# A change to a kernel

A Trainium2 kernel in raw Bass. Each change is traced through the code before it is run; then its result is given, and at the end why.

## The inputs

From the reference program:

~~~python
D_MODEL = 2048
BATCH = 1
SEQ = 256
DEPTH = 2
N_HEADS = 32
HEAD_DIM = 64
SWA_KV_HEADS = 4
SWA_WINDOW = 128
Q_BLOCK = 128
NSA_KV_HEADS = 4
CMP_LEN = 32
CMP_STRIDE = 16
CMP_HIDDEN = 512
SEL_LEN = 64
SEL_TOPK = 16
NSA_WINDOW = 512
D_FF = 5632
CONV_WIDTH = 3
RMS_EPS = 1e-6
MASK_VALUE = -1e30
FORCE_VALUE = 1e30
N_MIXERS = 2
N_SWA_LAYERS = (DEPTH + 1) // 2
N_NSA_LAYERS = DEPTH // 2
SWA_IN = N_HEADS * HEAD_DIM + 2 * SWA_KV_HEADS * HEAD_DIM
NSA_IN = N_HEADS * HEAD_DIM + 6 * NSA_KV_HEADS * HEAD_DIM + 3 * N_HEADS
F32 = jnp.float32
kernel_name = 'hybrid_swa_sink_nsa_convffn'
_drawn_inputs = setup_inputs
def setup_inputs(seed: int = 0) -> dict:
    key = jax.random.key(seed)
    ks = iter(jax.random.split(key, 32))
    def rnd(shape, scale):
        return jax.random.normal(next(ks), shape, jnp.float32) * scale
    HD = N_HEADS * HEAD_DIM
    return {
        'x': rnd((BATCH, SEQ, D_MODEL), 1.0),
        'norm_g': 1.0 + rnd((DEPTH, 4, D_MODEL), 0.02),
        'swa_w_in': rnd((N_SWA_LAYERS, D_MODEL, SWA_IN), D_MODEL ** -0.5),
        'swa_b_in': rnd((N_SWA_LAYERS, SWA_IN), 0.02),
        'swa_sinks': rnd((N_SWA_LAYERS, N_HEADS), 0.5),
        'swa_w_o': rnd((N_SWA_LAYERS, HD, D_MODEL), HD ** -0.5),
        'swa_b_o': rnd((N_SWA_LAYERS, D_MODEL), 0.02),
        'nsa_w_in': rnd((N_NSA_LAYERS, D_MODEL, NSA_IN), D_MODEL ** -0.5),
        'nsa_cmp_pe': rnd((N_NSA_LAYERS, 2, CMP_LEN, HEAD_DIM), 0.1),
        'nsa_cmp_w1': rnd((N_NSA_LAYERS, 2, CMP_LEN * HEAD_DIM, CMP_HIDDEN), (CMP_LEN * HEAD_DIM) ** -0.5),
        'nsa_cmp_b1': rnd((N_NSA_LAYERS, 2, CMP_HIDDEN), 0.02),
        'nsa_cmp_w2': rnd((N_NSA_LAYERS, 2, CMP_HIDDEN, HEAD_DIM), CMP_HIDDEN ** -0.5),
        'nsa_cmp_b2': rnd((N_NSA_LAYERS, 2, HEAD_DIM), 0.02),
        'nsa_w_o': rnd((N_NSA_LAYERS, HD, D_MODEL), HD ** -0.5),
        'ffn_w_gate': rnd((DEPTH, D_MODEL, D_FF), D_MODEL ** -0.5),
        'ffn_w_up': rnd((DEPTH, D_MODEL, D_FF), D_MODEL ** -0.5),
        'ffn_conv_w': rnd((DEPTH, CONV_WIDTH, D_FF), CONV_WIDTH ** -0.5),
        'ffn_conv_b': rnd((DEPTH, D_FF), 0.02),
        'ffn_w_down': rnd((DEPTH, D_FF, D_MODEL), D_FF ** -0.5),
    }
def setup_inputs(seed=0):
    import zlib
    import numpy as np
    out = dict(_drawn_inputs(seed))
    spreads = {}
    factors = {'nsa_cmp_b1': 6.862, 'nsa_cmp_b2': 4.131, 'ffn_conv_b': 3.557}
    for name, (base, spread) in spreads.items():
        noise = np.random.default_rng([zlib.crc32(name.encode()), seed]).standard_normal(out[name].shape)
        drawn = base * np.exp(spread * noise) if base else spread * noise
        out[name] = jnp.asarray(drawn.astype(out[name].dtype))
    for name, factor in factors.items():
        out[name] = (out[name] * factor).astype(out[name].dtype)
    return out
~~~

## The kernel

This version passes the check below. Parts that the changes do not touch are left out, as marked.

~~~python
from contextlib import ExitStack
import numpy as np
import concourse.bass as bass
from concourse import mybir
F32 = mybir.dt.float32
F32R = mybir.dt.float32r
ALU = mybir.AluOpType
ACT = mybir.ActivationFunctionType
P = 128
S = 256
D = 2048
F = 5632
HD = 64
NH = 32
GROUPS = 4
HPG = NH // GROUPS
KT = D // P
FT = F // P
UNIT = 512
# ... lines 20 to 23 left out
RING = 4
# ... lines 25 to 31 left out
FAR = 1e30
NO_KEY = 1e20
CAUSAL = S // 2 * 3
TT = S // P
NP = 16
KV0, Q0, O0, FF0, DN0 = 0, 1, 5, 9, 31
KC1, KS1, KW1, WK1, WV1, Q1, O1, FF1, DN1 = 35, 36, 37, 38, 39, 40, 44, 48, 70
UNITS = 74
# ... lines 40 to 42 left out
MIXED += [(Q1, c) for c in range(8)]
TURNED_SUMS = 2
X_BANKS = 3
BLOCKS = 16
LAG = 2
FIRST_SLOT = 3
COMPRESSED, COMPRESSED_TURNED = -1, -2
LAST_SLOT = 47
PAIR_ORDER = [(0, c) for c in range(5)] + [(1, 0), (0, 5)] + [(1, c) for c in range(1, 6)] + [(0, 6), (0, 7), (1, 6), (1, 7)]
IDLE_PRODUCTS = (4, 3)
BLOCK_SPLITS = (8, 10, 12, 14)
FIRST_PRODUCTS = 10
OUT_PARTS = [(0, 4, 2), (4, 8, 4), (8, 12, 6), (12, 14, 7), (14, 15, 8), (15, 16, 9)]
def first_chunk(u):
    longer = min(max(u - DN0, 0), 4) + min(max(u - DN1, 0), 4)
    return CH * u + (CHF - CH) * longer
CHUNKS = first_chunk(UNITS)
MIXED_AT = first_chunk(KS1)
def used_up(u, c=CH - 1):
# ... lines 62 to 64 left out
def end_of(u):
    return first_chunk(u) + 14 if u in (O0, O1) else first_chunk(u + 1)
def halves_before(u):
    without = [b for base in (O0, DN0, O1, DN1) for b in range(base, base + 4)]
# ... lines 69 to 79 left out
def pair_steps():
    per, slots = len(attention_pairs(0)), CH * UT
    last = (GROUPS - 1) * per
    final = 2 * (per + LAG + 1) - 1
    at = [[[] for _ in range(slots)] for _ in range(GROUPS - 1)] + [[[] for _ in range(LAST_SLOT + 1)]]
    for k in range(2 * (GROUPS * per + LAG + 1)):
        m, h = divmod(k, 2)
        if m < last:
            slot = FIRST_SLOT + k * slots // (2 * per)
        else:
            slot = (GROUPS - 1) * slots + FIRST_SLOT + (k - 2 * last) * (LAST_SLOT - FIRST_SLOT) // final
# ... lines 91 to 93 left out
def block_steps():
# ... lines 95 to 97 left out
    scored = [(0, 2, 4, 6)] * 12 + [(0, 1, 3, 4)] * 4 + [(0, 2, 4, 6)] * 2
# ... lines 99 to 104 left out
    for b in range(BLOCKS + 2):
# ... lines 106 to 110 left out
        for k in range(4):
            put(scoring, at[b] + scored[b][k], (b, k))
# ... lines 113 to 127 left out
def build_program(nc, x, gains, stream, b_in, b_o, sinks, conv, pe, b1, w2, b2k, b2v, w_gates, out):
    with ExitStack() as ctx:
        def sb(name, shape, dt=F32, c=ctx):
# ... lines 131 to 133 left out
        sets = [ctx.enter_context(nc.psum_tensor(f"set{i}", [P, UT, 512], F32)) for i in range(2)]
        ps_scores = [[sets[1][:, 0, :], sets[1][:, 1, :]], [sets[0][:, 2, :], sets[0][:, 3, :]]]
# ... lines 136 to 144 left out
        with ExitStack() as c:
            turned = sb("turned", [2, 2, CAUSAL], F32, c)
# ... lines 147 to 189 left out
        with ExitStack() as c:
# ... lines 191 to 199 left out
            with ExitStack() as c2:
                qg = sb("qg", [UT, S], F32, c2)
# ... lines 202 to 209 left out
            with ExitStack() as c2:
                scored = sb("scored", [2, 2, CAUSAL], F32, c2)
            sb("hold_kv", [8 * S], F32, c)
            k_dup = sb("k_dup", [2, GROUPS, S], F32, c)
# ... lines 214 to 224 left out
            bias = sb("bias", [HPG, CAUSAL], F32, c)
# ... lines 226 to 239 left out
            with ExitStack() as c2:
                cmp_h = sb("cmp_h", [2, UT, GROUPS * NC], F32, c2)
                w2k_sb = sb("w2k_sb", [UT, P], F32, c2)
                w2v_sb = sb("w2v_sb", [UT, HD], F32, c2)
            with ExitStack() as c2:
                vc_g = sb("vc_g", [2, UT, 2, HD], F32R, c2)
# ... lines 246 to 272 left out
        scores_ready, scores_read, exp_ready = sem("scores_ready"), sem("scores_read"), sem("exp_ready")
# ... lines 274 to 287 left out
        cmp_scored, cmp_copied = sem("cmp_scored"), sem("cmp_copied")
# ... lines 289 to 296 left out
        def items_before(layer, g=0):
# ... lines 298 to 306 left out
        def group_pair(layer, m):
            return divmod(m, len(attention_pairs(layer)))
        def pair_heads(layer, m):
            return attention_pairs(layer)[group_pair(layer, m)[1]]
        def pair_item(layer, m):
            return attention_items(layer)[pair_heads(layer, m)[0]]
        def item(layer, m, h):
            g, n = group_pair(layer, m)
            return items_before(layer, g) + attention_pairs(layer)[n][h]
        def items_through(layer, m):
            return item(layer, m, -1) + 1
        def scaled_item(layer, m, h):
            g, n = group_pair(layer, m)
            return item(layer, m, h) if layer == 0 else item(layer, m, h) - (g + 1)
        def bias_made(layer, g, i, kind):
            if layer == 0:
                return HPG * g + i + 1
            before = bias_before(layer) + (HPG + 1) * g
            if g == 0:
                return before + (HPG + 1 if kind == "cmp" else i + 1)
            return before + (1 if kind == "cmp" else i + 2)
        def q_banks(u):
            return [2, 3] if u in (Q0 + 1, Q0 + 3, KW1, Q1) else [0, 1]
        def score_set(layer, g, n):
            return 0 if layer == 0 or g == GROUPS - 1 else n
        PAIRS = [GROUPS * len(attention_pairs(layer)) for layer in range(2)]
        def set_of(u):
            if u in (KV0, KC1):
                return 1
            if Q0 <= u <= O0 or KS1 <= u <= O1:
                return 0
            base = next(b for b in (DN1, FF1, O1, DN0, FF0, O0) if u >= b)
            return (u - base) % 2
        def before_in_set(u):
# ... lines 341 to 346 left out
        def _(sp):
            consts = [(conv_sb[:], conv), (b_in_sb[:], b_in), (sinks_sb[:], sinks.partition_broadcast(P)), (b1_sb[:], b1),
                      (b2v_sb[0:1, :], b2v)]
            for h in range(2):
                half_p = slice(h * HD, (h + 1) * HD)
# ... lines 352 to 377 left out
            def fetch_outputs(o):
                for n, (k, c) in enumerate(PAIR_ORDER):
# ... lines 380 to 382 left out
            fetch_run(2 * RING, first_chunk(O0))
            fetch_outputs(O0)
            fetch_run(first_chunk(O0 + 2), MIXED_AT)
            for n, (u, c) in enumerate(MIXED):
# ... lines 387 to 397 left out
        def _(pool):
# ... lines 399 to 405 left out
            nc.gpsimd.tensor_tensor(fold[:], ident[:, 0:HD], ident[:, HD:P], ALU.add).then_inc(filled, 1)
# ... lines 407 to 412 left out
            def causal(t, window):
                step(nc.gpsimd.affine_select(out=t[:, 0:P], in_=t[:, 0:P], compare_op=ALU.is_ge, fill=FAR,
                                             base=0, pattern=[[-1, P]], channel_multiplier=1))
                last = nc.gpsimd.affine_select(out=t[:, P:], in_=t[:, P:], compare_op=ALU.is_ge, fill=FAR,
                                               base=P, pattern=[[-1, S]], channel_multiplier=1)
                if window:
                    step(last)
                    last = nc.gpsimd.affine_select(out=t[:, P:], in_=t[:, P:], compare_op=ALU.is_ge, fill=FAR,
                                                   base=WINDOW - 1 - P, pattern=[[1, S]], channel_multiplier=-1)
                return last
            def bias_tables(layer):
# ... lines 424 to 427 left out
                for i in range(HPG):
                    slope = float(np.exp2(np.float32(-8.0 * (i + 1) / NH)))
                    step(nc.gpsimd.tensor_scalar(bias[:, i, :], dist[:], slope, 1.0, ALU.mult, ALU.mult))
                    causal(bias[:, i, :], layer == 0).then_inc(bias_ready, 1)
# ... lines 432 to 464 left out
            for layer in range(2):
                if layer == 1:
                    pool.wait_ge(chunk_used, first_chunk(KC1))
                    nc.gpsimd.memset(blocks[0][:, :, :, GROUPS * NC:HD].bitcast(F32), 0.0).then_inc(pads_ready, 1)
                    nc.gpsimd.memset(blocks[1][:, :, :, GROUPS * NC:HD].bitcast(F32), 0.0).then_inc(pads_ready, 1)
# ... lines 470 to 476 left out
                def normalize(m):
# ... lines 478 to 485 left out
                    for h, s in enumerate(pair_heads(layer, m)):
                        i, kind = attention_items(layer)[s]
                        if kind == "swa":
                            e = probs[:, b % 2, n, h, :]
                            nc.gpsimd.tensor_tensor(e[:, P:S], e[:, P:S], e[:, S:CAUSAL], ALU.add).then_inc(rows_merged, 1)
# ... lines 491 to 507 left out
                def next_bias(m):
# ... lines 509 to 511 left out
                    for h, s in enumerate(pair_heads(layer, m)):
# ... lines 513 to 515 left out
                        pool.wait_ge(scores_read, item(layer, m, h) + 1)
# ... lines 517 to 536 left out
        def _(pe):
            mm = nc.tensor.matmul
            def chunk(c, last_c, g, slot, u, rhs, width, kt0, at, tile_before=None, spread=0, low_ready=0):
                w = width
                for j in range(CK):
                    first, final = c == 0 and j == 0, c == last_c and j == CK - 1
                    r = rhs(kt0 + j)
                    def high(t):
                        cols = slice(j * UNIT + t * P, j * UNIT + (t + 1) * P)
                        return mm(sets[set_of(u)][:, t, 0:2 * w], whi[:, slot, cols], r, start=first, stop=final)
                    def low(t):
                        cols = slice(j * UNIT + t * P, j * UNIT + (t + 1) * P)
                        return mm(sets[set_of(u)][:, t, w:2 * w], wlo[:, slot, cols], r[:, 0:w], start=False, stop=False)
                    if first and low_ready:
                        pe.wait_ge(lo_ready, g + 1)
                        for t in range(UT):
                            if t >= CK and set_of(u) == 0:
                                pe.wait_ge(evacuated, UT * (u - 1) + CK * (t - 1))
                            elif at is not None:
                                pe.wait_ge(evacuated, at + t)
                            mm(sets[set_of(u)][:, t, 0:w], whi[:, slot, t * P:(t + 1) * P], r[:, 0:w], start=True, stop=False)
                            low(t)
                        pe.wait_ge(h_half, low_ready)
                        for t in range(UT):
                            mm(sets[set_of(u)][:, t, w:2 * w], whi[:, slot, t * P:(t + 1) * P], r[:, w:2 * w], start=False,
# ... lines 562 to 576 left out
                    for t in range(UT + 1):
# ... lines 578 to 586 left out
                        if final:
                            if t < UT:
                                low(t)
                            if t > 0:
                                last = high(t - 1)
                        else:
                            if t < UT:
                                high(t)
                            if t > 0:
                                last = low(t - 1)
                last.then_inc(chunk_used, 1)
            def unit(u, source, lp=None, width=S, waits=None, tile_before=None, after_chunk=None, spread=0, low_ready=0):
# ... lines 599 to 602 left out
                for c in range(n):
# ... lines 604 to 606 left out
                    chunk(c, n - 1, more_g + g0, g0 % RING, u, lambda kt: source[:, kt, :], width, CK * c, at,
# ... lines 608 to 610 left out
            def token_chunk(u, k, source, c, g, tile_before=None):
                n = CHF if source is hid else CH
# ... lines 613 to 616 left out
                for m, (j, t, i) in enumerate(turns):
                    kt = CK * c + j
                    cols = slice(j * UNIT, (j + 1) * UNIT)
# ... lines 620 to 625 left out
                    part = slice(S * (i == 2) + t * P, S * (i == 2) + (t + 1) * P)
                    w = wlo if i == 1 else whi
                    final = kt == CK * n - 1 and i == 2
                    ins = mm(sets[0][:, CK * (k % 2) + t, :], source[:, kt, part], w[:, g % RING, cols],
# ... lines 630 to 633 left out
            def token_unit(u, k, source, waits=None):
                for c in range(CHF if source is hid else CH):
                    if waits:
                        waits(c)
                    token_chunk(u, k, source, c, first_chunk(u) + c)
            def output_pair(u, waits, before):
                for n, (k, c) in enumerate(PAIR_ORDER):
                    if (u, k, c) == (O1, 1, 0):
                        pe.wait_ge(scores_read, items_before(1, GROUPS - 1))
                    waits(c)
                    token_chunk(u + k, k, os_, c, first_chunk(u) + n,
                                (lambda tile, n=n: before(n * UT + tile)) if n * UT <= LAST_SLOT else None)
            def turn_x(n, c):
                if n == 0:
                    pe.wait_ge(x_in[c], 16)
                    if c >= X_BANKS:
                        pe.wait_ge(x_copied, c - X_BANKS + 1)
                elif n < 4 and c == 0:
                    keep_busy(0)
                    pe.wait_ge(x_half, TT * (n - 1) + 1)
                else:
                    pe.wait_ge(x_ready, CH * (n - 1) + c + 1 - (TURNED_SUMS if n == 4 else 0))
                if n == 4 and c >= UT:
                    pe.wait_ge(out_ready, c - UT + 1)
                for kt in range(CK):
                    for t in range(TT):
                        if c == 0 and 1 <= n < 4:
                            if kt == 0 and t == 1:
                                ins.then_inc(x_half_turned, 1)
                                keep_busy(1)
# ... lines 664 to 675 left out
            def h_waits(n):
                def waits(c):
# ... lines 678 to 684 left out
                    elif c + 1 < CH:
# ... lines 686 to 694 left out
            def keep_busy(k):
                for _ in range(IDLE_PRODUCTS[k]):
                    mm(sets[1][:, UT - 1, 0:P], ones[:], ident[:], start=True, stop=True)
            def warm_up():
                for _ in range(FIRST_PRODUCTS):
                    mm(sets[1][:, UT - 1, 0:P], ones[:], ones[:], start=True, stop=True)
            def spread_r(n):
# ... lines 702 to 706 left out
                mm(norm_banks[n][:, UT - 1, 0:S], ones[:], diag[:].rearrange("p a b -> p (a b)"), start=True,
                   stop=True).then_inc(r_spread, 1)
            def q_chunk(u, c, g, banks, tile_before=None):
                slot = g % RING
                for j in range(CK):
# ... lines 712 to 717 left out
                    for n, (t, i) in enumerate(turns):
# ... lines 719 to 731 left out
                        cols = slice(j * UNIT + t * P, j * UNIT + (t + 1) * P)
                        w = (wlo if i == 2 else whi)[:, slot, cols]
                        ins = mm(sets[0][:, banks[t // 2], (t % 2) * S:(t % 2 + 1) * S], w, r[:, S:2 * S] if i == 1 else r[:, 0:S],
# ... lines 735 to 745 left out
            def attention(layer, host):
# ... lines 747 to 752 left out
                def scores(m, n):
                    i, kind = pair_item(layer, m)
                    g = group_pair(layer, m)[0]
                    if kind == "cmp" and m >= 1:
                        pe.wait_ge(scores_read, item(layer, m - 1, 0))
                    elif m >= 1 and (n == 0 or g == GROUPS - 1):
                        pe.wait_ge(scores_read, item(layer, m, 0))
                    if m == 0:
                        pe.wait_ge(k_dup_ready, 1 if layer == 0 else 5)
                    if kind == "cmp":
                        for p in range(HPG // 2):
                            pe.wait_ge(evacuated, UT * (q0 + g) + p + 1)
                            ins = mm(ps_scores[0][1][p * 2 * NP:(p + 1) * 2 * NP, 0:S], kc_all[:, g * 2 * NP:(g + 1) * 2 * NP],
                                     qg[:, p, :], start=True, stop=True)
                        ins.then_inc(cmp_scored, 1)
                        return
                    if kind == "swa":
                        pe.wait_ge(evacuated, UT * (q0 + g) + i // 2 + 1)
                    which = 1 if kind == "win" else 0
                    heads = [slice(h * HD, (h + 1) * HD) for h in range(2)]
                    for h, hp in enumerate(heads):
                        mm(ps_scores[score_set(layer, g, n)][h][:, P:CAUSAL], qg[hp, i // 2, P:S], k_dup[hp, which, g, :], start=True, stop=True)
                    for h, hp in enumerate(heads):
                        mm(ps_scores[score_set(layer, g, n)][h][:, 0:P], qg[hp, i // 2, 0:P], k_dup[hp, which, g, 0:P], start=True,
                           stop=True).then_inc(scores_ready, 1)
                def turn_scores(g):
                    pe.wait_ge(cmp_copied, g + 1)
                    for t in range(TT):
                        ins = nc.tensor.transpose(ps_scores[0][0][:, t * P:(t + 1) * P], scored_c[:, t * P:(t + 1) * P], ident[:])
                    ins.then_inc(scores_ready, 1)
                def turn(m, h):
                    s = item(layer, m, h)
                    if s >= 1:
                        pe.wait_ge(turned_copied, s)
                    if pair_item(layer, m)[1] == "cmp":
                        pe.wait_ge(cmp_probs, group_pair(layer, m)[0] + 1)
# ... lines 789 to 798 left out
                def outputs(m, n):
                    i, kind = pair_item(layer, m)
                    g = group_pair(layer, m)[0]
# ... lines 802 to 806 left out
                    def compressed(start):
                        mm(ps_o[:, 0:S], vc_g[:, 0, p].rearrange("p b d -> p (b d)"), turned_c[:, 0, :], start=start, stop=False)
                        mm(ps_o[:, 0:S], vc_g[:, 0, p].rearrange("p b d -> p (b d)"), turned_c[:, 1, :], start=False, stop=False)
                        return mm(ps_o[:, 0:S], vc_g[:, 1, p].rearrange("p b d -> p (b d)"), turned_c[:, 0, :], start=False,
# ... lines 811 to 817 left out
                    v = v_nat[:, 1 if kind == "win" else 0, :, g * HD:(g + 1) * HD]
                    for h in range(2):
                        mm(o[h * HD:(h + 1) * HD, 0:S], v[:, 0, :], turned[:, n, h, 0:S], start=starts, stop=False)
                    for h in range(2):
                        ins = mm(o[h * HD:(h + 1) * HD, P:S], v[:, 1, :], turned[:, n, h, S:CAUSAL], start=False,
# ... lines 823 to 825 left out
                    if kind == "win":
# ... lines 827 to 829 left out
                        mm(ps_o[:, 0:S], values[0], turned_c[:, 0, :], start=False, stop=False)
                        mm(ps_o[:, 0:S], values[0], turned_c[:, 1, :], start=False, stop=False)
                        mm(ps_o[:, 0:S], values[1], turned_c[:, 0, :], start=False, stop=True).then_inc(o_ready, 1)
                def pairs_before(tile):
                    for m, h in at[tile]:
                        if h == 0 and m < PAIRS[layer]:
                            scores(m, 0)
# ... lines 837 to 841 left out
                def blocks_before(tile):
                    for b, k in scoring[tile]:
                        if k == COMPRESSED:
                            scores(compressed_pair(b), 0)
                        if k == COMPRESSED_TURNED:
                            turn_scores(b // 4)
                        if b < BLOCKS and k in (0, 2):
                            pairs = block_pairs(b)
                            last_group = group_pair(layer, pairs[0])[0] == GROUPS - 1
                            if last_group or k == 0:
                                scores(pairs[k // 2], k // 2)
                            if k == 0 and not last_group:
                                scores(pairs[1], 1)
                        if k == 0 and b >= 2:
                            for n, m in enumerate(block_pairs(b - 2)):
                                outputs(m, n)
                    for b, k in turning[tile]:
                        if k == COMPRESSED:
                            turn(compressed_pair(b), 0)
                        else:
                            turn(block_pairs(b)[k // 2], k % 2)
                return pairs_before if layer == 0 else blocks_before
            def turn_values(which, b):
                for tt in range(TT):
                    for f in range(2):
                        ins = nc.tensor.transpose(sets[1][:, b, tt * S + f * P:tt * S + (f + 1) * P],
                                                  v_raw[:, which, f, tt * P:(tt + 1) * P], ident[:])
                ins.then_inc(v_turned, 1)
            def compress_chunk(u, c, g):
# ... lines 871 to 876 left out
                for j in range(CK):
                    kt = CK * c + j
                    both = blocks[n][:, kt].rearrange("p a b -> p (a b)")
                    cols = slice(j * UNIT, (j + 1) * UNIT)
                    mm(sets[1][:, 3 * n, :], both, whi[:, g % RING, cols], start=kt == 0, stop=False)
                    ins = mm(sets[1][:, 3 * n, :], both, wlo[:, g % RING, cols], start=False, stop=kt == KT - 1)
                ins.then_inc(chunk_used, 1)
            def fold_halves(n):
                pe.wait_ge(z_ready, n + 1)
                for t in range(UT):
                    at_t = n * S + t * HD
                    ins = mm(sets[1][:, 2, at_t:at_t + GROUPS * NC], z_sb[:, t * P:(t + 1) * P],
                             fold[:, 0:GROUPS * NC], start=True, stop=True)
                ins.then_inc(z_folded, 1)
            def gate_products(c):
# ... lines 892 to 895 left out
                for kt in (CK * c, CK * c + 1):
                    mm(o, wg_split[:, kt, 0, :], hs[:, kt, :], start=kt == 0, stop=False)
                    ins = mm(o[:, S:2 * S], wg_split[:, kt, 1, :], hs[:, kt, 0:S], start=False, stop=kt == KT - 1)
                if c == CH - 1:
                    ins.then_inc(gate_dot, 1)
            def compressed_keys_and_values():
# ... lines 902 to 908 left out
                for t in range(UT):
                    ins = mm(ps_turned[:, 0:GROUPS * NC], w2k_sb[:, t, :], cmp_h[:, 0, t, :],
                             start=t == 0, stop=t == UT - 1)
                ins.then_inc(kc_done, 1)
                o = ps_o[0:GROUPS * NC, 0:HD]
                for t in range(UT):
                    mm(o, cmp_h[:, 1, t, :], w2v_sb[:, t, :], start=t == 0, stop=False)
                mm(o, ones[0:1, 0:GROUPS * NC], b2v_sb[0:1, :], start=False, stop=True).then_inc(vc_done, 1)
            def repeat_values():
# ... lines 918 to 920 left out
                for g in range(GROUPS):
                    ins = mm(sets[1][:, 0, g * HD:(g + 1) * HD], repeat[0:GROUPS * NC, g].rearrange("p h n -> p (h n)"),
                             vc_all[0:GROUPS * NC, :], start=True, stop=True)
                ins.then_inc(vc_rep_done, 1)
            def mixed_units():
                for n, (u, c) in enumerate(MIXED):
# ... lines 927 to 1016 left out
        def _(act):
            A = nc.scalar.activation
            def split(g0, more=0, turn=0):
                slot = g0 % RING
                act.wait_ge(raw_in[slot], turn + 16 * (g0 // RING + 1))
                if g0 >= RING:
                    act.wait_ge(chunk_used, more + (g0 - RING + 1))
                A(whi[:, slot, :], raw[:, slot, :], ACT.Copy).then_inc(hi_ready, 1)
            def loop_terms(lp):
                return (lp[0] * lp[1], lp[0] * (lp[1] // RING * 16), lp[0] * lp[2]) if lp else (0, 0, 0)
            def unit_first_half(u, lp=None, bias_of=None, scale=1.0, width=S, by_tile=False):
# ... lines 1028 to 1030 left out
                if bias_of is None:
                    if scale == 1.0 and not by_tile:
                        A(half[:, st, :, 0:width], sets[st][:, :, 0:width], ACT.Copy).then_inc(half_ready, UT)
                    else:
                        for t in range(UT):
                            A(half[:, st, t, :], sets[st][:, t, 0:S], ACT.Copy, scale=scale).then_inc(half_ready, 1)
                else:
                    for t in range(UT):
                        A(half[:, st, t, :], sets[st][:, t, 0:S], ACT.Identity, bias=bias_of(t),
                          scale=scale).then_inc(half_ready, 1)
            def unit(u, evac, lp=None, done=RING, after_split=None, norm_next=False):
# ... lines 1042 to 1044 left out
                last = u == UNITS - 1
# ... lines 1046 to 1054 left out
            def take_root(k):
                act.wait_ge(total_sq, k + 1)
                A(root[:], sq_total[:], ACT.Sqrt, bias=eps[:], scale=1.0 / D).then_inc(root_ready, 1)
# ... lines 1058 to 1069 left out
            def high_of_h(n, gain, c):
                if c > 0:
                    act.wait_ge(x_turned, CH * n + c + 1)
                for kt in range(CK):
# ... lines 1074 to 1080 left out
                    ins = A(hs[:, c * CK + kt, 0:S], norm_banks[n][:, turn_bank(c, kt, 0), kt * S:(kt + 1) * S], ACT.Copy,
                            scale=g_sb[:, gain, c * CK + kt:c * CK + kt + 1])
# ... lines 1083 to 1091 left out
            def bias_kv(which):
                act.wait_ge(summed, which + 1)
                t = (k_raw, v_raw)[which]
                for f in range(2):
                    b = 16 + 2 * which + f
                    A(t[:, 0, f, :], t[:, 0, f, :], ACT.Identity, bias=b_in_sb[:, b:b + 1]).then_inc(kv_biased, 1)
# ... lines 1098 to 1137 left out
            def y_evac(u, n, k):
                biased = O0 <= u < O0 + 4
                def evac():
                    for t in range(TT):
# ... lines 1142 to 1152 left out
                        if k == 3:
                            act.wait_ge(y_squared, 8 * n + 7 + t)
                            act.wait_ge(y_part_ready, n + 1)
                            A(root[:, t:t + 1], sq_y[:, t, 3:4], ACT.Sqrt, bias=y_part[:, t:t + 1],
                              scale=1.0 / D).then_inc(y_root, 1)
                return evac
            def attention(layer, host):
# ... lines 1160 to 1163 left out
                def copy_turned(m, h):
                    act.wait_ge(probs_turned, item(layer, m, h) + 1)
# ... lines 1166 to 1178 left out
                def copy_scores(m):
                    g = group_pair(layer, m)[0]
                    act.wait_ge(cmp_scored, g + 1)
                    A(scored_c[:], ps_scores[0][1][:, 0:S], ACT.Copy).then_inc(cmp_copied, 1)
                def exponents(m, h):
                    g, n = group_pair(layer, m)
                    i, kind = attention_items(layer)[attention_pairs(layer)[n][h]]
                    if kind == "cmp":
                        act.wait_ge(cmp_step, g * 6 + 3)
                        A(probs_c[:], probs_c[:], ACT.Exp, scale=-1.0).then_inc(exp_ready, 1)
                        return
                    act.wait_ge(scores_read, item(layer, m, h) + 1)
                    pair_block, b = block_of(layer, m)
                    ends = (0, P, CAUSAL)
                    for t in range(TT):
                        cols = slice(ends[t], ends[t + 1])
                        ins = A(probs[:, pair_block % 2, b, h, cols], scored[:, b, h, cols], ACT.Exp, bias=neg_max[:, b, h, t:t + 1],
                                scale=-1.0, accum_out=sums[:, b, h, t:t + 1])
                    if kind == "swa":
                        ins = A(sink_e[:, b, h, :], neg_max[:, b, h, :], ACT.Exp,
                                bias=sinks_sb[:, g * HPG + i:g * HPG + i + 1])
# ... lines 1200 to 1251 left out
            for layer in range(2):
# ... lines 1253 to 1255 left out
                else:
                    prenorm(2, 4, KC1)
                    def kc_evac():
                        act.dma_start(wg_raw[:], w_gates).then_inc(late_in, 16)
                        act.dma_start(w2k_sb[:, :, 0:HD], w2[:, 0]).then_inc(late_in, 16)
                        act.dma_start(w2k_sb[:, :, HD:P], w2[:, 0]).then_inc(late_in, 16)
# ... lines 1262 to 1292 left out
                def after_values():
# ... lines 1294 to 1299 left out
                    A(gates[:].rearrange("p a b -> p (a b)"), ps_turned[:, S:S + TT * 96], ACT.Exp,
                      scale=-1.0).then_inc(gate_exp, 1)
                    act.wait_ge(cmp_made, 1)
                    for par in range(2):
                        hp = slice(par * HD, (par + 1) * HD)
# ... lines 1305 to 1309 left out
                    A(vc_all[0:GROUPS * NC, :], ps_o[0:GROUPS * NC, 0:HD], ACT.Copy).then_inc(vc_ready, 1)
                def q_bias(u):
                    if layer == 1:
                        return
                    for t in range(UT):
                        act.wait_ge(prepared, 2)
                        act.wait_ge(q_scaled, UT * (u - Q0) + t + 1)
                        A(qg[:, t, :], qg[:, t, :], ACT.Identity,
                          bias=b_q[:, UT * (u - Q0) + t:UT * (u - Q0) + t + 1]).then_inc(evacuated, 1)
                def copy_repeated():
                    act.wait_ge(vc_rep_done, 1)
                    A(vc_rep[:, 0, :], sets[1][:, 0, 0:GROUPS * HD], ACT.Copy).then_inc(vc_rep_hi, 1)
# ... lines 1322 to 1325 left out
                def mixed_splits():
                    for n in range(RING, len(MIXED) + RING):
                        split(MIXED_AT + n)
# ... lines 1329 to 1367 left out
                def ffn_pair(ff, lp, f, first=False):
                    more, turn, _ = loop_terms(lp)
                    unit(ff, lambda: unit_first_half(ff, lp), lp, done=CH if first else RING)
                    g0 = first_chunk(ff + 1)
                    for c in range(RING, CH):
                        split(g0 + c, more, turn)
                    act.wait_ge(conv_step, f * 3 + (3 * NF * layer + 3))
                    A(gate[:], gate[:], ACT.Silu).then_inc(gate_ready, 1)
                    for c in range(CH, CH + RING - 1):
                        split(g0 + c, more, turn)
                    unit_first_half(ff + 1, lp)
                    split(g0 + CH + RING - 1, more, turn)
# ... lines 1380 to 1389 left out
            for c in range(CH):
                act.wait_ge(x_turned, CH * 4 + c + 1)
                for part in [slice(0, CK)] if c < CH - 1 else [slice(0, 1), slice(1, 2)]:
# ... lines 1393 to 1396 left out
        def _(dve):
            V = nc.vector
            def split(g0, more=0):
                slot = g0 % RING
                dve.wait_ge(hi_ready, more + (g0 + 1))
                V.tensor_tensor(wlo[:, slot, :], raw[:, slot, :], whi[:, slot, :].bitcast(F32),
                                ALU.subtract).then_inc(lo_ready, 1)
            def loop_terms(lp):
                return (lp[0] * lp[1], lp[0] * lp[2]) if lp else (0, 0)
            def unit(u, evac, lp=None, done=RING, after_split=None, norm_next=False):
                more, _ = loop_terms(lp)
                n = CHF if (DN0 <= u < DN0 + 4 or u >= DN1) else CH
                g0 = first_chunk(u)
                last = u == UNITS - 1
                for c in range(done, n + (0 if last else RING - 1)):
                    split(g0 + c, more)
                    if after_split:
                        after_split(c)
                evac()
                if not norm_next:
                    split(g0 + n + RING - 1, more)
            def add_halves(u, dst, lp=None, scale=None, width=S):
                _, more_e = loop_terms(lp)
                st = set_of(u)
                for t in range(UT):
                    dve.wait_ge(half_ready, more_e + (halves_before(u) + t + 1))
                    b, h = sets[st][:, t, width:2 * width], half[:, st, t, 0:width]
                    if scale is None:
                        ins = V.tensor_tensor(dst(t), h, b, ALU.add)
                    else:
                        ins = V.scalar_tensor_tensor(dst(t), b, scale, h, ALU.mult, ALU.add)
# ... lines 1428 to 1446 left out
            def low_of_h(n, gain, c):
                dve.wait_ge(*((h_hi_half, n) if c == 0 else (h_hi_ready, h_before(n) + c + 1)))
                for kt in range(CK):
# ... lines 1450 to 1453 left out
                    if k == 0:
                        for t, src in enumerate(turned_half(n)):
                            at_t = slice(t * P, (t + 1) * P)
# ... lines 1457 to 1479 left out
            def split_first():
                for j in range(CK):
                    cols = slice(j * UNIT, (j + 1) * UNIT)
                    dve.wait_ge((hi_first, hi_ready)[j], 1)
                    V.tensor_tensor(wlo[:, 0, cols], raw[:, 0, cols], whi[:, 0, cols].bitcast(F32),
                                    ALU.subtract).then_inc((lo_first, lo_ready)[j], 1)
            def first_norm():
                dve.wait_ge(gains_in, 16)
                for c in range(CH):
# ... lines 1489 to 1491 left out
                    else:
                        split(c)
                    if c >= 2:
                        copy_x(c - 2)
                split(first_chunk(Q0))
                copy_x(CH - 2)
                copy_x(CH - 1)
                split(first_chunk(Q0) + 1)
                token_r(sq_x, x_squared, 8, 0)
                make_diag()
                split(first_chunk(Q0) + 2)
                add_halves(KV0, lambda t: (k_raw if t < 2 else v_raw)[:, 0, t % 2, :])
                split(first_chunk(Q0) + RING - 1)
            def after_q0_split(c):
# ... lines 1506 to 1511 left out
                if c == RING + 3:
                    dve.wait_ge(const_in, 16 * N_CONST)
                    V.tensor_scalar(b_q[:], b_in_sb[:, 0:16], -HD ** -0.5, None, ALU.mult).then_inc(prepared, 1)
# ... lines 1515 to 1523 left out
            def scale_y(u, n, k, t):
                cols = slice(k * UNIT, (k + 1) * UNIT)
                gain = gain_rows[:, cols].rearrange("p (a f) -> p a f", a=CK)
                part = y[:, CK * k:CK * (k + 1), t, :]
                dve.wait_ge(y_squared, 8 * n + 2 * k + t + 1)
                if O0 <= u < O0 + 4:
# ... lines 1530 to 1533 left out
            def y_evac(u, n, k):
                def evac():
                    if k == 0:
                        dve.wait_ge(rows_in, 16 * (n + 1))
                        if u == O0:
                            dve.wait_ge(bo_in, 16)
                    if O0 <= u < O0 + 4:
# ... lines 1541 to 1551 left out
            def add_y(lo, hi, done, by, f=slice(0, FC)):
# ... lines 1553 to 1555 left out
                ins.then_inc(done, by)
            def norms(n, u_last, gain, u=None):
# ... lines 1558 to 1581 left out
                    inverse_of_y(n, t)
                    V.scalar_tensor_tensor(x_sb[:, 0, t, 0:P], y[:, 0, t, 0:P], r_token[:, t:t + 1], x_sb[:, 0, t, 0:P],
                                           ALU.mult, ALU.add).then_inc(x_half, 1)
                add_y(0, 1, x_ready, 1, slice(P, FC))
                last_y()
                low_of_h(n + 1, gain, 0)
                add_y(1, 2, x_ready, 1)
                add_y(2, 4, x_ready, 2)
                low_of_h(n + 1, gain, 1)
                split(g0 + 3)
                low_of_h(n + 1, gain, 2)
                add_y(4, 6, x_ready, 2)
                split(g0 + 4)
                low_of_h(n + 1, gain, 3)
                add_y(6, 8, x_ready, 2)
                split(g0 + 5)
                low_of_h(n + 1, gain, 4)
                split(g0 + 6)
                low_of_h(n + 1, gain, 5)
                split(g0 + 7)
# ... lines 1602 to 1616 left out
            def attention(layer, host):
# ... lines 1618 to 1621 left out
                def add_bias(m, h):
                    g, n = group_pair(layer, m)
                    i, kind = attention_items(layer)[attention_pairs(layer)[n][h]]
                    b = 0 if kind == "cmp" else block_of(layer, m)[1]
                    dve.wait_ge(scores_ready, item(layer, m, h) + 1)
                    dve.wait_ge(bias_ready, bias_made(layer, g, i, kind))
                    if kind == "cmp":
# ... lines 1629 to 1631 left out
                        V.tensor_tensor(flat, ps_scores[0][0][:, 0:TT * HPG * NP], bias_c[:].rearrange("p a b n -> p (a b n)"),
                                        ALU.add).then_inc(scores_read, 1)
                        dve.wait_ge(scores_read, item(layer, m, h) + 1)
# ... lines 1635 to 1637 left out
                        dve.wait_ge(cmp_step, g * 6 + 2)
                        V.tensor_tensor(probs_c[:], probs_c[:], low_c[:].unsqueeze(3).to_broadcast([P, TT, HPG, NP]),
                                        ALU.subtract).then_inc(cmp_step, 1)
                        return
                    dve.sem_inc(passed_dve, 1)
                    ends = (0, P, CAUSAL)
                    for t in range(TT):
                        cols = slice(ends[t], ends[t + 1])
                        ins = V.tensor_tensor_reduce(
                            out=scored[:, b, h, cols], in0=ps_scores[score_set(layer, g, b)][h][:, cols], in1=bias[:, i, cols], scale=1.0,
                            scalar=neg_sinks[:, g * HPG + i:g * HPG + i + 1] if kind == "swa" else NO_KEY,
                            op0=ALU.add, op1=ALU.min, accum_out=neg_max[:, b, h, t:t + 1])
                    ins.then_inc(scores_read, 1)
                def reciprocals(m):
                    g = group_pair(layer, m)[0]
                    i, kind = pair_item(layer, m)
                    dve.wait_ge(exp_ready, items_through(layer, m))
                    if kind == "cmp":
# ... lines 1656 to 1683 left out
                def pair_low(m):
                    g = group_pair(layer, m)[0]
                    p = pair_item(layer, m)[0] // 2
# ... lines 1687 to 1694 left out
                def pairs_step(tile):
                    for m, h in at[tile]:
# ... lines 1697 to 1702 left out
                        elif m % 2 == 0 and m >= LAG + 2:
# ... lines 1704 to 1724 left out
            def attention_unit(u, evac, step):
                g0 = first_chunk(u)
                for tile in range(CH * UT):
# ... lines 1728 to 1730 left out
                    if tile >= UT and tile % UT == 2:
                        split(g0 + RING + tile // UT - 1)
                evac(1)
                split(g0 + CH + RING - 1)
            def output_pair(u, evacs, step):
                g0 = first_chunk(u)
                for tile in range(len(PAIR_ORDER) * UT):
                    if tile <= LAST_SLOT:
                        step(tile)
                    if tile >= UT and tile % UT == 2:
                        split(g0 + RING + tile // UT - 1)
# ... lines 1742 to 1751 left out
            def build_blocks(n, of_group=None):
                for j in range(GROUPS) if of_group is None else (of_group,):
                    hp = (j % 2) * HD
# ... lines 1755 to 1761 left out
            for layer in range(2):
# ... lines 1763 to 1801 left out
                def q_evac(u, halves=(0, 1)):
                    g = u - q0
                    for half_unit in halves:
# ... lines 1805 to 1808 left out
                        if layer == 1 and g > 0:
                            dve.wait_ge(scores_ready, items_before(layer, g))
# ... lines 1811 to 1912 left out
    for layer in range(2):
# ... lines 1914 to 1948 left out
~~~

## The check

Each version is built for the chip and then run in the instruction-level simulator with its race detector on. The run must end, and the outputs must be finite and agree with the reference within bounds. A version can fail by a data race, a semaphore race, a deadlock, NaN or inf, wrong values, a read of memory that it has not written, or a refusal by the build. The simulator fills memory that was never written with NaN and refuses most reads of bytes that still belong to an earlier tile. The race detector takes semaphore waits and drains, with what follows from them, as order. Queue order serves between TensorE's matmuls and transposes, except in the row-tile case below; on another engine it does not order a compute instruction's write after an earlier compute instruction's read, whatever the distance. It also counts as data races, when nothing orders them, two engines on one PSUM bank and 32-partition quadrant, reads included; two matmuls from different row tiles of one tiling mode into one bank and quadrant; and two Pool instructions in which different Q7 cores both read or both write the same 16 partitions, the cores being counted from each operand's start partition. A wait on an engine's compute instruction covers its earlier compute instructions. Most reads of SBUF or PSUM bytes last written under another tensor's name are refused, padding included.

## Change 1, to the kernel above

~~~diff
--- before.py
+++ after.py
@@ -327,8 +327,6 @@
             return before + (1 if kind == "cmp" else i + 2)
         def q_banks(u):
             return [2, 3] if u in (Q0 + 1, Q0 + 3, KW1, Q1) else [0, 1]
-        def score_set(layer, g, n):
-            return 0 if layer == 0 or g == GROUPS - 1 else n
         PAIRS = [GROUPS * len(attention_pairs(layer)) for layer in range(2)]
         def set_of(u):
             if u in (KV0, KC1):
@@ -771,10 +769,20 @@
                     which = 1 if kind == "win" else 0
                     heads = [slice(h * HD, (h + 1) * HD) for h in range(2)]
                     for h, hp in enumerate(heads):
-                        mm(ps_scores[score_set(layer, g, n)][h][:, P:CAUSAL], qg[hp, i // 2, P:S], k_dup[hp, which, g, :], start=True, stop=True)
+                        mm(ps_scores[0][h][:, P:CAUSAL], qg[hp, i // 2, P:S], k_dup[hp, which, g, :], start=True, stop=True)
                     for h, hp in enumerate(heads):
-                        mm(ps_scores[score_set(layer, g, n)][h][:, 0:P], qg[hp, i // 2, 0:P], k_dup[hp, which, g, 0:P], start=True,
+                        mm(ps_scores[0][h][:, 0:P], qg[hp, i // 2, 0:P], k_dup[hp, which, g, 0:P], start=True,
                            stop=True).then_inc(scores_ready, 1)
+                def scores_of_both(m):
+                    i, g = pair_item(layer, m)[0], group_pair(layer, m)[0]
+                    pe.wait_ge(scores_read, item(layer, m, 0))
+                    heads = [slice(h * HD, (h + 1) * HD) for h in range(2)]
+                    for h, hp in enumerate(heads):
+                        mm(ps_scores[0][h].rearrange("p (k s) -> p k s", k=2), qg[hp, i // 2, P:S], k_dup[hp, :, g, :], start=True,
+                           stop=True)
+                    for h, hp in enumerate(heads):
+                        mm(ps_scores[1][h][:, 0:S].rearrange("p (k s) -> p k s", k=2), qg[hp, i // 2, 0:P], k_dup[hp, :, g, 0:P],
+                           start=True, stop=True).then_inc(scores_ready, (1, 3)[h])
                 def turn_scores(g):
                     pe.wait_ge(cmp_copied, g + 1)
                     for t in range(TT):
@@ -848,10 +856,10 @@
                         if b < BLOCKS and k in (0, 2):
                             pairs = block_pairs(b)
                             last_group = group_pair(layer, pairs[0])[0] == GROUPS - 1
-                            if last_group or k == 0:
+                            if last_group:
                                 scores(pairs[k // 2], k // 2)
-                            if k == 0 and not last_group:
-                                scores(pairs[1], 1)
+                            elif k == 0:
+                                scores_of_both(pairs[0])
                         if k == 0 and b >= 2:
                             for n, m in enumerate(block_pairs(b - 2)):
                                 outputs(m, n)
@@ -1643,8 +1651,14 @@
                     ends = (0, P, CAUSAL)
                     for t in range(TT):
                         cols = slice(ends[t], ends[t + 1])
+                        if layer == 0 or g == GROUPS - 1:
+                            source = ps_scores[0][h][:, cols]
+                        elif t == 0:
+                            source = ps_scores[1][h][:, b * P:(b + 1) * P]
+                        else:
+                            source = ps_scores[0][h][:, b * S:(b + 1) * S]
                         ins = V.tensor_tensor_reduce(
-                            out=scored[:, b, h, cols], in0=ps_scores[score_set(layer, g, b)][h][:, cols], in1=bias[:, i, cols], scale=1.0,
+                            out=scored[:, b, h, cols], in0=source, in1=bias[:, i, cols], scale=1.0,
                             scalar=neg_sinks[:, g * HPG + i:g * HPG + i + 1] if kind == "swa" else NO_KEY,
                             op0=ALU.add, op1=ALU.min, accum_out=neg_max[:, b, h, t:t + 1])
                     ins.then_inc(scores_read, 1)
~~~

### Trace

1. Hunks in order.
- (a) `score_set` is removed. It gave set 0 for layer 0 and for group 3, and set `n` otherwise.
- (b) `scores` always writes `ps_scores[0]`. New `scores_of_both(m)` writes `ps_scores[0][h]` with 512 columns and `ps_scores[1][h]` with 256 columns, and increments `scores_ready` by 1 and then 3.
- (c) `blocks_before` calls `scores_of_both(pairs[0])` once per block at k == 0 for groups 0 to 2.
- (d) `add_bias` picks its PSUM source from the new layout.

2. Removed name. The printed uses of `score_set` are the two matmuls and the DVE read, and all three are replaced. For layer 0 and for group 3 the sources are `ps_scores[0][h]` as before. That part closes.

3. Shapes in (b). `ps_scores[0][h]` is `sets[1][:, h, :]`, so `[P, 512]` becomes `[P, 2, 256]`. The moving operand `k_dup[hp, :, g, :]` is 64 partitions by 2 by 256, and the stationary `qg[hp, i // 2, P:S]` is 64 by 128. The output is 512 fp32 columns, exactly one 2 KiB bank, which the Trainium skill's PSUM page allows for one matmul. The second product is 2 by 128 into columns 0:256 of `sets[0][:, 2 + h, :]`. Operands are legal.

4. Do the two heads' row tiles share a bank? h = 0 contracts partitions 0–63 and h = 1 contracts 64–127. Their outputs go to banks `sets[1]` 0 and 1, then `sets[0]` 2 and 3. All four differ, so no pair of row tiles meets in a bank. Every product has `start=True` and is complete in itself, so accumulation state is harmless.

5. Does the DVE read the right columns? For t = 0 it needs queries 0–127 against keys 0–127: `ps_scores[1][h][:, b*128:(b+1)*128]`. For t = 1 it needs queries 128–255 against 256 keys: `ps_scores[0][h][:, b*256:(b+1)*256]`. This requires pair b = 0 to use `which` 0 and pair b = 1 to be `win`. `outputs` closes `ps_o` with `stop=True` and `o_ready` under `kind == "win"`, so the window pair comes second. The lists themselves are left out, but the printed lines agree with this.

6. Semaphore values. Let s be `item(layer, pairs[0], 0)`. The old code made four increments, s to s+4. The new code goes s to s+1 after the h = 0 product into `ps_scores[1][0]`, then to s+4 after h = 1. `add_bias(m0, 0)` waits for s+1 and reads banks written by products 1 and 3; matmuls complete in program order. The other three reads wait for s+2, s+3 and s+4, all met after product 4. The fourth product writes `sets[0]` bank 3, which the h = 0 reader does not touch. An increment above 1 already occurs on compute instructions (`half_ready, UT`). This closes.

7. Entry wait of the combined products: `pe.wait_ge(scores_read, item(layer, m, 0))`. All earlier items, the group's compressed item included, have been read. ACT's read of `ps_scores[0][1]` in `copy_scores` was awaited by `turn_scores` through `cmp_copied`. The old first pair waited for the same value and the old second pair for nothing, so no new cycle arises. The dropped `k_dup_ready` wait applied only to m == 0, which is the compressed pair in layer 1. For O1, `(1, 0)` waits for `items_before(1, GROUPS - 1)` before using banks 2 and 3, which covers the combined reads.

8. Who else writes `ps_scores[0]`? The compressed scores of the next group do: `mm(ps_scores[0][1][p * 2 * NP:..., 0:S], ...)`. Their wait is `pe.wait_ge(scores_read, item(layer, m - 1, 0))`. Take m as the compressed pair of group 1, and m-1 as the window pair of group 0's last block. The value `item(m-1, 0)` says that every item before that pair has been read. It does not include the window pair's own two reads.

9. Was this enough earlier? The window pair had n = 1, so `score_set` put it in `ps_scores[1]`, banks 2 and 3 of `sets[0]`. The compressed scores touched bank 1 of `sets[1]`, last used by the first pair of the block, whose reads the wait covers. It was exact for the old layout. Now the window pair's t = 1 source is `ps_scores[0][h][:, 256:512]`. For h = 1 this is the very bank that the compressed matmuls write at columns 0:256. The columns differ, so values survive, but bank and quadrants are shared. The Trainium skill's PSUM page states that a TensorE write with a VectorE read in one bank and quadrant collides even on disjoint columns.

10. Could another wait order them? The compressed products also wait for `evacuated >= UT * (q0 + g) + p + 1`, up to all four tiles of the new query unit. In layer 1 `q_bias` returns at once, so the increments belong to the DVE's `q_evac`. If `add_bias(m-1, 1)` stood earlier on the DVE, this wait would cover it. `attention_unit` issues `evac(1)` after its 32 tiles. Before evacuating, the DVE waits for `scores_ready >= items_before(layer, g)`, a PE condition and not a read condition.

11. Where does the last read stand? Groups 0 to 2 use scoring offsets `(0, 2, 4, 6)` over four blocks. The placement `at[b]` is left out. With 32 tiles and four blocks, a spacing of 8 is natural. The compressed steps of a group need the unit's evacuation and must precede its first block, so that block begins a few tiles in. With a first tile of 3, block 3 is at 27 and its reads are at 27, 29, 31 and 33. Tile 33 belongs to the next unit, behind `evac(1)`. Any first tile of 2 or more gives the same result under that spacing.

12. Supporting evidence: groups 0 to 2 issued both pairs' scores at k == 0 although the second pair is read at k = 2 and 3. This lets `qg` be replaced before those reads. The compressed wait stops at `item(m - 1, 0)`, so it does not wait for those reads either. Both indicate reads that trail the evacuation.

13. Follow-on accesses: `copy_scores` on ACT reads the same bank 1 after `cmp_scored` and can meet the DVE read too. `turn_scores` waits only for `cmp_copied` and writes `ps_scores[0][0]`, which holds the window pair's h = 0 scores in columns 256:512. No printed wait orders the last window reads before these.

14. Weighing. Shapes, counts, values and the in-group waits hold. The compressed write into bank 1 of `sets[1]` at a group change is guarded by a threshold that leaves out the window pair's two reads, of which h = 1's is now in that bank. It would be safe only if the unprinted schedule puts both reads ahead of `evac(1)`, and the offsets point the other way. The forecast is a PSUM bank conflict between PE and DVE, reported as a data race.

Verdict before the run: it fails with a data race (chance of passing: 24 in 100).

### Result

The version failed with a data race.

~~~text
PsumBankConflict: PSUM bank conflict (core 0): DVE READ(set1) and the earlier Activation READ(set1) both use PSUM bank 5, partitions 0-31, and nothing orders them: the earlier instruction is Activation instruction #775 and engine DVE is only synchronized with Activation instructions through #774.
Prior Instruction I-11031 : ACT Activation wait:S[cmp_scored]>=2 out=[dt.float32@scored_c_set:[[256, 128], [1, 256]]] in=[dt.float32@set1_set+512:[[2048, 128], [1, 256]], 0, 1, 0] func=ActivationFunctionType.Copy  update:S[cmp_copied]++1
Current Instruction I-13522 : DVE TENSOR_TENSOR_REDUCE_ADD_MIN out=[dt.float32@scored_set+1280:[[1536, 128], [1, 256]], dt.float32@neg_max_set+7:[[8, 128], [1, 1]]] in=[dt.float32@set1_set+768:[[2048, 128], [1, 256]], dt.float32@bias_set+2816:[[3072, 128], [1, 256]], 100000000000000000000, 1] isa_opcode=174 verify=True op_name=TENSOR_TENSOR_REDUCE_ADD_MIN rd1_en=True subdim=0 shape=CustomDveShape.TTSS imm2=0.0 row=1 perf_max=0 stateful=False 
~~~

## Trying a fix

Steps 8 to 13 hold this fault; step 13 names the pair. ACT #775 is `copy_scores` of group 1 (`cmp_scored` >= 2), and the DVE reads `set1_set+768`, the window scores of h = 1. The compressed wait must count both window reads, which also guards `turn_scores`.

~~~diff
--- before.py
+++ after.py
@@ -753,5 +753,5 @@
                     g = group_pair(layer, m)[0]
                     if kind == "cmp" and m >= 1:
-                        pe.wait_ge(scores_read, item(layer, m - 1, 0))
+                        pe.wait_ge(scores_read, item(layer, m, 0))
                     elif m >= 1 and (n == 0 or g == GROUPS - 1):
                         pe.wait_ge(scores_read, item(layer, m, 0))
~~~

With `item(layer, m, 0)` the compressed products follow every earlier score read; `cmp_scored` and `cmp_copied` carry that order to ACT and the transposes. The risk is a deadlock if the DVE needs later PE work before its last window read. That read likely falls at tile 5 or earlier of the next unit, before the first split at tile 6, and the DVE needed ACT only through #774. Passing is the likelier outcome. Chance of passing: 80 in 100.

The patched version deadlocked.

~~~text
DeadlockException: Deadlock detected!
simulate(): machine quiescent with 5 timeline(s) still parked — deadlock:
  Core 0: PE waits for DVE, DVE waits for ACT, ACT waits for PE.
  The program has branches, so an instruction said to be still to come may never run.
  Core 0: PE is stuck at I-6208 (EventSemaphore, just before kernel.py:763): scores_read (Sem162) is 48 and must be >= 49. DVE I-14739 (ISA, kernel.py:1660) would add 1, but comes 7 instructions after I-13514, where DVE is stuck; 51 more instructions would add to it.
  Core 0: DVE is stuck at I-13514 (EventSemaphore, just before kernel.py:1692): exp_ready (Sem163) is 46 and must be >= 47. ACT I-11029 (Activation, kernel.py:1203) would add 1, but comes 3 instructions after I-11025, where ACT is stuck; 53 more instructions would add to it.
[cut]
~~~

### A second try, on top of the first

The first cause was right, but its patch fell short: the longer wait closes a cycle. `scores_read` stands at 48 of 49, so only the read of h = 1 is missing. The DVE stands before it at `exp_ready` >= 47, which needs the exponents three instructions behind ACT's stop, and ACT waits for PE. What ACT waits for lies in the cut part, likely work PE issues after the compressed products. The compressed bank must therefore not be h = 1's bank. The read of h = 0, which fills the count to 48, is already done, and its bank `ps_scores[0][0]` is where `turn_scores` writes anyway. So from group 1 on, the compressed products and `copy_scores` belong in that bank, behind `item(layer, m - 1, 1)`. Group 0 has no earlier scores and keeps bank 1.

~~~diff
--- before.py
+++ after.py
@@ -753,5 +753,5 @@
                     g = group_pair(layer, m)[0]
                     if kind == "cmp" and m >= 1:
-                        pe.wait_ge(scores_read, item(layer, m, 0))
+                        pe.wait_ge(scores_read, item(layer, m - 1, 1))
                     elif m >= 1 and (n == 0 or g == GROUPS - 1):
                         pe.wait_ge(scores_read, item(layer, m, 0))
@@ -761,5 +761,5 @@
                         for p in range(HPG // 2):
                             pe.wait_ge(evacuated, UT * (q0 + g) + p + 1)
-                            ins = mm(ps_scores[0][1][p * 2 * NP:(p + 1) * 2 * NP, 0:S], kc_all[:, g * 2 * NP:(g + 1) * 2 * NP],
+                            ins = mm(ps_scores[0][1 if g == 0 else 0][p * 2 * NP:(p + 1) * 2 * NP, 0:S], kc_all[:, g * 2 * NP:(g + 1) * 2 * NP],
                                      qg[:, p, :], start=True, stop=True)
                         ins.then_inc(cmp_scored, 1)
@@ -1188,5 +1188,5 @@
                     g = group_pair(layer, m)[0]
                     act.wait_ge(cmp_scored, g + 1)
-                    A(scored_c[:], ps_scores[0][1][:, 0:S], ACT.Copy).then_inc(cmp_copied, 1)
+                    A(scored_c[:], ps_scores[0][1 if g == 0 else 0][:, 0:S], ACT.Copy).then_inc(cmp_copied, 1)
                 def exponents(m, h):
                     g, n = group_pair(layer, m)
~~~

The wait asks for 48, which the deadlocked run had reached with PE parked at this place. The products, ACT's copy and the transposes then use one bank in turn, ordered by `scores_read`, `cmp_scored` and `cmp_copied`, while the last window read keeps banks of h = 1. The next window scores still wait for all reads. Groups 2 and 3 rest on a left-out schedule, likely the same, and another hidden race remains possible; passing outweighs these. Chance of passing: 84 in 100.

The patched version passed the check.

The run confirms that the new bank and the wait for 48 remove the reported conflict and close no cycle; the patched version was not run on a chip. The fault is cured and the combined products stay, at the price of PE waiting for one more read. "The compressed wait must count both window reads" is false: h = 0's is enough once the bank changes. What ACT waited for and groups 2 and 3's schedule were guesses. No run tested the choice of group 0's bank alone. "Group 0 has no earlier scores" holds within layer 1 only: layer 0's scores used that bank too. "The compressed bank must therefore not be h = 1's bank" holds only while the compressed products keep their place in PE's order and `copy_scores` gets no wait of its own for the last window read.

## Why change 1 failed

The deciding rule is in the message and in the Trainium skill's PSUM page: two engines on one bank and quadrant conflict, even with two reads at disjoint columns. On a chip, overlapping reads raise `PSUM_COLLISION` and mostly return wrong data, so the harm is real when they coincide.

Before the change, `score_set` returned n = 1 for this window pair. Its scores lay in banks 2 and 3 of `sets[0]`, away from the compressed products, the copy and the transposes, so `item(layer, m - 1, 0)` was enough.

The deadlock adds a second rule: a wait may count only increments that can be reached while the waiting engine stands still. The last window read could not be reached in that way, and the h = 0 read could. With the compressed products at their place in PE's order, a longer wait alone could therefore not give the order, and the patch took them out of the h = 1 bank.

The trace in hindsight. Steps 8 and 9 decided it: the threshold leaves out the window pair's two reads, now in banks that the compressed step uses. Step 13 named the reported pair; step 14 forecast the PE write against the DVE read, which the message does not name, and that forecast is false. The deadlock shows that the h = 1 read, the only DVE window read in bank 1 of `sets[1]`, needs ACT, which needs an increment that PE gives only with or after its last compressed product. That write is therefore ordered before the read, and step 14's "safe only if" both reads come first is too narrow. ACT's copy had no such order with the read. Steps 10 to 12 rested on the left-out `q_evac` body, the unprinted `at[b]` and an inferred purpose. The runs do not settle whether step 13's further hazard, `turn_scores` writing `ps_scores[0][0]` beside the h = 0 window read, was present. The patched version rules it out, since the compressed products, and with them the copy and the transposes, now follow that read. The deadlock shows what no step asked: which of the two reads PE can wait for.

To carry over. When a change moves scores into another PSUM bank, list every other engine's access to that bank and recount each wait's threshold against the moved reads. Disjoint columns do not help, even between two reads. Before raising a threshold, check that the counted increments need nothing that the waiting engine issues later; if they do, look for another cure, such as another bank or a later place for the access in that engine's order.
